# A change to a kernel

A Trainium2 kernel in raw Bass for eight cores. Each change is traced through the code before it is run; then its result is given, and at the end why.

## The inputs

From the reference program:

~~~python
D_MODEL = 1024
BATCH = 8
SEQ = 4096
DEPTH = 1
PLE_DIM = 256
MIX_WIDTH = D_MODEL
SSM_WIDTH = MIX_WIDTH // 2
POOL_WIDTH = MIX_WIDTH - SSM_WIDTH
SSM_GROUP = 16
SSM_GROUPS = SSM_WIDTH // SSM_GROUP
SSM_STATE = 64
POOL_WINDOWS = (2, 4, 8, 16)
POOL_GROUPS = len(POOL_WINDOWS)
POOL_GROUP_WIDTH = POOL_WIDTH // POOL_GROUPS
POOL_PAD = max(POOL_WINDOWS)
D_FF = 2816
FFN_RES = 0.5
EPS = 1e-6
DT_MIN = 1e-3
DT_MAX = 1e-1
def setup_inputs(seed: int = 0) -> dict:
    key = jax.random.key(seed)
    ks = iter(jax.random.split(key, 48))
    f32 = jnp.float32
    def nrm(shape, scale):
        return jax.random.normal(next(ks), shape, f32) * scale
    def gain(shape):
        return 1.0 + nrm(shape, 0.02)
    x = nrm((BATCH, SEQ, D_MODEL), 1.0)
    p = nrm((DEPTH, BATCH, SEQ, PLE_DIM), 1.0)
    ffn1_norm = gain((DEPTH, D_MODEL))
    ffn1_w1 = nrm((DEPTH, D_MODEL, D_FF), D_MODEL ** -0.5)
    ffn1_w3 = nrm((DEPTH, D_MODEL, D_FF), D_MODEL ** -0.5)
    ffn1_w2 = nrm((DEPTH, D_FF, D_MODEL), D_FF ** -0.5)
    mix_norm = gain((DEPTH, D_MODEL))
    w_in = nrm((DEPTH, D_MODEL, MIX_WIDTH), D_MODEL ** -0.5)
    a_re = -0.5 + nrm((DEPTH, SSM_GROUPS, SSM_STATE), 0.01)
    a_im = math.pi * jnp.arange(SSM_STATE, dtype=f32)[None, None, :] + nrm((DEPTH, SSM_GROUPS, SSM_STATE), 0.01)
    log_dt = jax.random.uniform(next(ks), (DEPTH, SSM_GROUPS), f32, math.log(DT_MIN), math.log(DT_MAX))
    b_re = nrm((DEPTH, SSM_GROUPS, SSM_STATE, SSM_GROUP), (2 * SSM_GROUP) ** -0.5)
    b_im = nrm((DEPTH, SSM_GROUPS, SSM_STATE, SSM_GROUP), (2 * SSM_GROUP) ** -0.5)
    c_re = nrm((DEPTH, SSM_GROUPS, SSM_GROUP, SSM_STATE), (2 * SSM_STATE) ** -0.5)
    c_im = nrm((DEPTH, SSM_GROUPS, SSM_GROUP, SSM_STATE), (2 * SSM_STATE) ** -0.5)
    d_skip = nrm((DEPTH, SSM_WIDTH), 1.0)
    w_glu = nrm((DEPTH, SSM_WIDTH, SSM_WIDTH), SSM_WIDTH ** -0.5)
    b_glu = nrm((DEPTH, SSM_WIDTH), 0.01)
    w_pool = nrm((DEPTH, POOL_GROUPS, POOL_GROUP_WIDTH, POOL_GROUP_WIDTH), POOL_GROUP_WIDTH ** -0.5)
    pool_scale = gain((DEPTH, POOL_WIDTH))
    ssm_out_norm = gain((DEPTH, SSM_WIDTH))
    pool_out_norm = gain((DEPTH, POOL_WIDTH))
    w_out = nrm((DEPTH, MIX_WIDTH, D_MODEL), MIX_WIDTH ** -0.5)
    ffn2_norm = gain((DEPTH, D_MODEL))
    ffn2_w1 = nrm((DEPTH, D_MODEL, D_FF), D_MODEL ** -0.5)
    ffn2_w3 = nrm((DEPTH, D_MODEL, D_FF), D_MODEL ** -0.5)
    ffn2_w2 = nrm((DEPTH, D_FF, D_MODEL), D_FF ** -0.5)
    ple_gate_norm = gain((DEPTH, D_MODEL))
    w_ple_gate = nrm((DEPTH, D_MODEL, D_MODEL), D_MODEL ** -0.5)
    w_ple_proj = nrm((DEPTH, PLE_DIM, D_MODEL), PLE_DIM ** -0.5)
    ple_norm = gain((DEPTH, D_MODEL))
    final_norm = gain((D_MODEL,))
    return {'x': x, 'p': p,
            'ffn1_norm': ffn1_norm, 'ffn1_w1': ffn1_w1, 'ffn1_w3': ffn1_w3, 'ffn1_w2': ffn1_w2,
            'mix_norm': mix_norm, 'w_in': w_in,
            'a_re': a_re, 'a_im': a_im, 'log_dt': log_dt, 'b_re': b_re, 'b_im': b_im,
            'c_re': c_re, 'c_im': c_im, 'd_skip': d_skip, 'w_glu': w_glu, 'b_glu': b_glu,
            'w_pool': w_pool, 'pool_scale': pool_scale,
            'ssm_out_norm': ssm_out_norm, 'pool_out_norm': pool_out_norm, 'w_out': w_out,
            'ffn2_norm': ffn2_norm, 'ffn2_w1': ffn2_w1, 'ffn2_w3': ffn2_w3, 'ffn2_w2': ffn2_w2,
            'ple_gate_norm': ple_gate_norm, 'w_ple_gate': w_ple_gate, 'w_ple_proj': w_ple_proj,
            'ple_norm': ple_norm, 'final_norm': final_norm}
~~~

## The kernel

This version passes the check below. Parts that the changes do not touch are left out, as marked.

~~~python
import math
from contextlib import ExitStack
import numpy as np
import concourse.bass as bass
import concourse.mybir as mybir
from concourse.bass_utils import run_bass_kernel_spmd
F32 = mybir.dt.float32
BF16 = mybir.dt.bfloat16
I32 = mybir.dt.int32
AF = mybir.ActivationFunctionType
ALU = mybir.AluOpType
D = 1024
SEQ = 4096
W = 512
# ... lines 15 to 36 left out
BPOS = {n: i for i, n in enumerate(BLOCKS)}
def build_program(n_win=NWIN):
    nc = bass.Bass("TRN2", target_bir_lowering=False, dynamic_dma_scratch_size=4096)
    def din(name, shape, dt=F32):
        return nc.dram_tensor(name, list(shape), dt, kind="ExternalInput").ap()
    x = din("x", [NWIN, 128, 8, W])
    pin = din("p", [NWIN, 128, 2, W])
    wpack = din("wpack", [len(BLOCKS), 128, 2, HALF])
    wpool_d = din("wpool", [128, 512])
    cols_d = din("cols", [128, 64])
    dcol_d = din("dcol", [128, 32])
    s5a_d = din("s5a", [128, 3, 16])
    s5b_d = din("s5b", [128, 2, 16, 16])
    s5c_d = din("s5c", [128, 2, 16, 16])
    ident_d = din("ident", [128, 128])
    cmask_d = din("cmask", [128, 128])
    pcorr_d = din("pcorr", [128, 4, 16])
    out = nc.dram_tensor("out", [NWIN, 128, 8, W], F32, kind="ExternalOutput").ap()
    scratch = nc.dram_tensor("wscratch", [len(BLOCKS), 128, SLOT], BF16, kind="Internal").ap()
    ffns = [(0, 1), (1, 1)]
    for i in range(n_win):
        ffns.append((i, 2))
# ... lines 59 to 70 stand in the diff
        rm_nr[("mix", w)] = len(rm_nr) + 1
        hm_nr[("mix", w)] = 8 * len(hm_nr)
        number(*[("P", w, mt) for mt in range(4)])
        number(*[("Z", w, s) for s in range(8)])
        number(("U", w, 0), ("U", w, 1))
        number(*[("V", w, q4) for q4 in range(4)])
    def number_x(xw):
        number_sum(("x", xw))
        rf_nr[("x", xw)] = len(rf_nr) + 1
    def number_embed(v):
        number(*[("E", v, mt) for mt in range(8)])
        number_sum(("e", v))
    def number_ple_norm(v):
        number_sum(("ple", v))
        rm_nr[("ple", v)] = len(rm_nr) + 1
        hm_nr[("gate", v)] = 8 * len(hm_nr)
    def number_fin(v):
        number_sum(("fin", v))
        rm_nr[("fin", v)] = len(rm_nr) + 1
    def number_back(w, v=None):
# ... lines 91 to 106 left out
        number_sum(("f2", w))
        rf_nr[("f2", w)] = len(rf_nr) + 1
    LAST = n_win - 1
# ... lines 110 to 131 left out
    def phase(f, w, side):
        n0 = len(loads)
# ... lines 134 to 139 left out
        phases.append((f, w, range(n0, len(loads))))
# ... lines 141 to 151 left out
    load_nr = {key: n for n, key in enumerate(loads)}
    direct = [key for key in loads[0:19]] + [("win_pool", 0), ("win_ssm", 0)]
    direct_nr = {key: b for b, key in enumerate(direct)}
    slot_level, level = {}, [0] * NSLOT
    for n, key in enumerate(loads):
        if key not in direct_nr:
            level[n % NSLOT] += 16
        slot_level[key] = level[n % NSLOT]
    with ExitStack() as st:
        def sb(name, shape, dt):
            return st.enter_context(nc.sbuf_tensor("sb_" + name, list(shape), dt))
        def sem(name):
            return st.enter_context(nc.semaphore(name))
# ... lines 165 to 182 left out
        sqF = sb("sqF", [128, 8, W], BF16)
# ... lines 184 to 213 left out
        sqM = hnM
# ... lines 215 to 227 left out
        sm = vpf[:, 0:640].rearrange("p (a c) -> p a c", a=40)
        smi = vpf[:, 640:656].bitcast(I32)
        pw = vpf[:, 656:944].rearrange("p (k r g) -> p k r g", k=9, r=2)
        bbar = vpf[:, 944:1456].rearrange("p (a g c) -> p a g c", a=2, g=16)
        TE = vpf[:, 1456:1968].rearrange("p (c g) -> p c g", g=16)
        plf = pooled[:].rearrange("p a b -> p (a b)").bitcast(F32)
        s5b = plf[:, 0:512].rearrange("p (a g c) -> p a g c", a=2, g=16)
        s5c = plf[:, 512:1024].rearrange("p (a g c) -> p a g c", a=2, g=16)
        gtmp = Uf[:, 0:128]
        are, aim, ldt = s5a[:, 0, :], s5a[:, 1, :], s5a[:, 2, :]
        def S(i):
            return sm[:, i, :]
        f_full = sem("f_full")
        silu_done = sem("silu_done")
        hid_done = sem("hid_done")
        d_done = sem("d_done")
        d_sq = sem("d_sq")
        hnF_ready = sem("hnF_ready")
# ... lines 246 to 251 stand in the diff
        rt_M = sem("rt_M")
        rt_E = sem("rt_E")
        const_in = sem("const_in")
        const_ok = sem("const_ok")
        wpool_in = sem("wpool_in")
        p_in = sem("p_in")
        w_cast = [sem("w_cast%d" % b) for b in range(len(BLOCKS))]
        w_in = [sem("w_in%d" % s) for s in range(NSLOT)]
        stage_in = [sem("stage_in%d" % t) for t in range(3)]
        cast_done = sem("cast_done")
        x_back = [sem("x_back%d" % k) for k in range(8)]
        out_done = [sem("out_done%d" % k) for k in range(8)]
        xr_in = [sem("xr_in%d" % s) for s in range(4)]
        x_sq = sem("x_sq")
        pro_act = sem("pro_act")
        pro_dve = sem("pro_dve")
        rt_ready = sem("rt_ready")
        dve_step = sem("dve_step")
# ... lines 270 to 279 left out
        o_sq = sem("o_sq")
# ... lines 281 to 285 left out
        def bank(key):
            return psum[:, 4 + tiles[key] % 3, :]
        def bankb(key):
            return psb[:, 4 + tiles[key] % 3, :]
        def full(key):
            return m_full, tiles[key] + 1
        def freed(key):
            return m_free[tiles[key] % 3], tiles[key] // 3 + 1
        def sum_full(key):
            return s_full, sums[key] + 1
        def up_bank(m, second):
            return psum[:, 2 * (m % 2) + second, :]
        def dn_bank(dt_):
            return psum[:, dt_ % 4, :]
        def up_full(q, m, second):
            return f_full, 52 * q + 2 * m + second + 1
        def dn_full(q, dt_):
            return f_full, 52 * q + 44 + dt_ + 1
# ... lines 304 to 307 left out
                return cast_done, 2 * direct_nr[key] + 2
            return w_in[load_nr[key] % NSLOT], slot_level[key]
        def used_up(key):
            name, w = key
            if name[0] == "f":
                q = fq[(w, int(name[1]))]
                return up_full(q, 2 * int(name[5:]) + 1, 1) if name[3:5] == "up" else dn_full(q, int(name[5:]))
            last = {"win_ssm": ("Z", w, 7), "win_pool": ("P", w, 3), "glu": ("G", w, 3), "wout0": ("O", w, 3), "wout1": ("O", w, 7),
                    "gate0": ("g", w, 3), "gate1": ("g", w, 7), "proj": ("E", w, 7)}
            return full(last[name])
        @block.tensor
        def tensor_program(pe):
            def begin(key):
                t = tiles[key]
                if t >= 3:
                    pe.wait_ge(m_free[t % 3], t // 3)
            def begin_sum(key):
                if sums[key] > 0:
# ... lines 326 to 331 stand in the diff
                ins.then_inc(m_full, 1)
            def ffn(w, f, side):
                q = fq[(w, f)]
                for m in range(NM):
                    next(side, None)
                    blk = ("f%d_up%d" % (f, m // 2), w)
                    if m % 2 == 0:
                        pe.wait_ge(*loaded(blk))
                    for second in range(2):
                        if m >= 2:
                            pe.wait_ge(hid_done, NM * q + m - 1)
                        elif q > 0:
                            pe.wait_ge(d_done, 8 * (q - 1) + 4 + 2 * m + second + 1)
                        for k in range(8):
                            if m == 0 and second == 0:
                                pe.wait_ge(hnF_ready, 8 * q + k + 1)
                            o = (((m % 2) * 2 + second) * 8 + k) * 128
                            ins = pe.matmul(up_bank(m, second), lhsT=slot_of(blk)[:, o:o + 128], rhs=hnF[:, k, :], start=k == 0, stop=k == 7)
                        ins.then_inc(f_full, 1)
                for dt_ in range(8):
                    next(side, None)
                    blk = ("f%d_dn%d" % (f, dt_), w)
                    pe.wait_ge(*loaded(blk))
                    if dt_ == 0:
                        pe.wait_ge(silu_done, NM * q + 21)
                    elif dt_ >= 4:
                        pe.wait_ge(d_done, 8 * q + dt_ - 3)
                    for k in range(NM):
                        if dt_ == 0 and k >= 20:
                            pe.wait_ge(hid_done, NM * q + k + 1)
                        ins = pe.matmul(dn_bank(dt_), lhsT=slot_of(blk)[:, k * 128:(k + 1) * 128], rhs=hid[:, k, :], start=k == 0, stop=k == NM - 1)
                    ins.then_inc(f_full, 1)
                for _ in side:
# ... lines 365 to 382 left out
            def turn(w, kc):
                if kc == 0:
                    for qq in range(4):
                        pe.wait_ge(*freed(("Y", w, qq)))
                key = ("T", w, kc)
                begin(key)
                for t in range(8):
                    for ph in range(2):
                        hp = slice(ph * 64, ph * 64 + 64)
                        ins = pe.transpose(bankb(key)[hp, t * 64:(t + 1) * 64], Y2[hp, t, kc * 64:(kc + 1) * 64], identb[hp, hp])
                ins.then_inc(m_full, 1)
            def pool_out(w, gi):
                if gi == 0:
                    if w == 0:
                        pe.wait_ge(wpool_in, 16)
                    pe.wait_ge(pool_ready, w + 1)
                key = ("W", w, gi)
                begin(key)
                pe.matmul(bank(key), lhsT=wpool[:, gi * 128:(gi + 1) * 128], rhs=pooled[:, gi, :], start=True, stop=True).then_inc(m_full, 1)
            def sum_pool_out(w):
                begin_sum(("pool", w))
                for k in range(4):
                    pe.wait_ge(*freed(("W", w, k)))
# ... lines 406 to 416 stand in the diff
                    pe.wait_ge(*loaded(blk))
                if m == 0:
                    pe.wait_ge(hnM_ready, hm_nr[("gate", v)] + 8)
                begin(("g", v, m))
                product(("g", v, m), lambda k: slot_of(blk)[:, ((m % 4) * 8 + k) * 128:((m % 4) * 8 + k + 1) * 128], hnM, 8)
            def sum_fin(v):
                begin_sum(("fin", v))
                for k in range(8):
                    pe.wait_ge(fin_sq, 8 * v + k + 1)
                    ins = add_up(sqF, k, 8)
                ins.then_inc(s_full, 1)
            def ssm_gate(w, mt):
                if mt == 0:
                    pe.wait_ge(*loaded(("glu", w)))
                    for kc in range(4):
                        pe.wait_ge(*freed(("T", w, kc)))
                begin(("G", w, mt))
                product(("G", w, mt), lambda k: slot_of(("glu", w))[:, (mt * 4 + k) * 128:(mt * 4 + k + 1) * 128], ysb, 4)
            def sum_ssm(w):
                begin_sum(("ssm", w))
                for k in range(4):
                    pe.wait_ge(yg_sq, 4 * w + k + 1)
                    ins = add_up(sqM, k, 4)
                ins.then_inc(s_full, 1)
            def mix_out(w, m):
                blk = ("wout%d" % (m // 4), w)
                if m % 4 == 0:
                    pe.wait_ge(*loaded(blk))
                if m == 0:
                    pe.wait_ge(yn, 8 * w + 8)
# ... lines 447 to 463 stand in the diff
                key = ("Z", w, s)
                begin(key)
                for k in range(8):
                    ins = pe.matmul(bank(key)[0:64, :], lhsT=hnM[:, k, s:W:8], rhs=slot_of(("win_ssm", w))[:, k * 512:(k + 1) * 512], start=k == 0, stop=k == 7)
                ins.then_inc(m_full, 1)
            def chunk_in(w, gb):
                if gb == 0:
                    for s in range(8):
                        pe.wait_ge(*freed(("Z", w, s)))
                key = ("U", w, gb)
                begin(key)
                for gg in range(16):
                    g = gb * 16 + gg
                    ins = pe.transpose(bankb(key)[:, gg * 64:(gg + 1) * 64], Z2f[:, g * 128:(g + 1) * 128], identb[0:64, 0:64])
                ins.then_inc(m_full, 1)
            def chunk_state(w, q4):
                if q4 == 0:
                    if w == 0:
                        pe.wait_ge(rt_ready, 32)
                        for g in (29, 30, 31):
                            pe.wait_ge(*freed(("PT", g)))
                    for gb in range(2):
                        pe.wait_ge(*freed(("U", w, gb)))
                key = ("V", w, q4)
                begin(key)
                ri = q4 // 2
                for half in range(2):
                    for g8 in range(8):
                        g = half * 16 + (q4 % 2) * 8 + g8
                        ins = pe.matmul(bank(key)[half * 64:(half + 1) * 64, g8 * 64:(g8 + 1) * 64], lhsT=PT[:, g, ri * 64:(ri + 1) * 64],
                                        rhs=U[:, g, :], start=True, stop=True)
                ins.then_inc(m_full, 1)
            def pool_in(w, mt):
                if mt == 0:
                    pe.wait_ge(*loaded(("win_pool", w)))
                    pe.wait_ge(hnM_ready, hm_nr[("mix", w)] + 8)
# ... lines 500 to 505 stand in the diff
                    ins = add_up(sqF, k, 8)
                ins.then_inc(s_full, 1)
            def embed(v, mt):
                if mt == 0:
                    pe.wait_ge(p_in, 16 * (v + 1))
                    pe.wait_ge(*loaded(("proj", v)))
# ... lines 512 to 522 stand in the diff
                sum_x(1)
                yield
                yield
                pe.wait_ge(pro_dve, 4)
                for g in range(32):
                    gp = g % 16
                    hs = slice((g // 16) * 64, (g // 16) * 64 + 64)
                    key = ("PT", g)
                    begin(key)
                    pe.transpose(bank(key)[:, 0:64], Pr[hs, gp, :], ident[hs, hs])
                    pe.transpose(bank(key)[:, 64:128], Pi[hs, gp, :], ident[hs, hs]).then_inc(m_full, 1)
                    if g % 6 == 5 or g == 31:
                        yield
                yield
                yield
                pe.wait_ge(pro_dve, 5)
                for g in range(32):
                    gp = g % 16
                    hs = slice((g // 16) * 64, (g // 16) * 64 + 64)
# ... lines 542 to 547 left out
            def front_back(w):
# ... lines 549 to 573 left out
                for _ in range(4):
# ... lines 575 to 607 left out
            def front(i):
                w, xw = i + 1, i + 2
# ... lines 610 to 612 left out
                for _ in range(3):
# ... lines 614 to 635 left out
                sum_x(xw)
# ... lines 637 to 689 left out
            def last_embeds():
# ... lines 691 to 703 left out
                for _ in range(3):
# ... lines 705 to 707 left out
                for _ in range(3):
# ... lines 709 to 729 left out
        def scalar_program(act):
            def square(dst, src, sem_):
                act.activation(out=dst, in_=src, func=AF.Square, bias=0.0, scale=1.0).then_inc(sem_, 1)
            def root(key, dst, sem_, inv_n):
# ... lines 734 to 736 left out
                act.wait_ge(s_free, sums[key] + 1)
                act.activation(out=dst[:], in_=dst[:], func=AF.Exp, bias=0.0, scale=-0.5).then_inc(sem_, 1)
                nc.scalar.preload_act_table_set("silu_and_others")
            def read_out(key, dst, src):
                act.wait_ge(*full(key))
                act.copy(out=dst, in_=src).then_inc(m_free[tiles[key] % 3], 1)
            def ffn(w, f, side):
                q = fq[(w, f)]
# ... lines 745 to 750 left out
                for dt_ in range(8):
                    next(side, None)
                    act.wait_ge(d_done, 8 * q + dt_ + 1)
                    square(sqF[:, dt_, :], hT[:, w % 2, dt_, :], d_sq)
                for _ in side:
                    pass
            def gelu_sq(w, qq):
                act.wait_ge(*full(("Y", w, qq)))
                if qq >= 2:
                    act.wait_ge(*freed(("Y", w, qq - 2)))
# ... lines 761 to 765 left out
            def pool_scaled(w, gi):
# ... lines 767 to 769 left out
                act.activation(out=sqF[:, gi, :], in_=bank(key), func=AF.Square, bias=0.0, scale=pscw[:, gi:gi + 1]).then_inc(m_free[tiles[key] % 3], 1)
            def ple_tanh(v, m):
# ... lines 772 to 775 left out
                act.activation(out=tb[:, m % 4, :], in_=bank(key), func=AF.Tanh, bias=0.0, scale=0.5).then_inc(m_free[tiles[key] % 3], 1)
            def fin_square(v, m):
                act.wait_ge(e_added, 8 * v + m + 1)
                square(sqF[:, m, :], hT[:, v % 2, m, :], fin_sq)
            def ssm_tanh(w, mt):
                key = ("G", w, mt)
                act.wait_ge(*full(key))
                act.activation(out=tb[:, mt, :], in_=bank(key), func=AF.Tanh, bias=bglu2[:, mt:mt + 1], scale=0.25).then_inc(m_free[tiles[key] % 3], 1)
            def ssm_square(w, k):
                act.wait_ge(yg, 4 * w + k + 1)
                square(sqM[:, k, :], yf[:, k, :], yg_sq)
            def out_square(w, m):
                act.wait_ge(*freed(("O", w, m)))
                square(sqM[:, m, :], hT[:, w % 2, m, :], o_sq)
# ... lines 790 to 793 left out
            def reload(xw, *ks):
                for k in ks:
                    if xw >= 2:
                        act.wait_ge(out_done[k], 16 * (xw - 1))
                    act.dma_start(out=hT[:, xw % 2, k, :], in_=x[xw, :, k, :]).then_inc(x_back[k], 16)
            def embed(v, mt):
                key = ("E", v, mt)
                act.wait_ge(*full(key))
                act.activation(out=e_bf[:, mt, :], in_=bank(key), func=AF.Copy, bias=0.0, scale=ple2[:, mt:mt + 1])
                square(sqF[:, mt, :], bank(key), m_free[tiles[key] % 3])
# ... lines 804 to 827 left out
            def x_square(k):
                act.wait_ge(xr_in[k % 4], 16 * (1 + k // 4))
                square(sqF[:, k, :], xr[:, k % 4, :], x_sq)
# ... lines 831 to 853 left out
            def front_back(w):
                root(("mix", w), rstdM, rt_M, 1.0 / D)
# ... lines 856 to 887 left out
                for _ in range(4):
# ... lines 889 to 927 left out
                root(("f2", w), rstdF, rt_F, 1.0 / D)
            def front(i):
                w, xw = i + 1, i + 2
                yield
                root(("mix", w), rstdM, rt_M, 1.0 / D)
                for _ in range(4):
# ... lines 934 to 955 left out
                root(("x", xw), rstdF, rt_F, 1.0 / D)
# ... lines 957 to 963 left out
            def back(w):
# ... lines 965 to 969 left out
                root(("ple", v), rstdM, rt_M, 1.0 / D)
# ... lines 971 to 985 left out
                act.wait_ge(*freed(("Y", w, 2)))
                act.wait_ge(*freed(("Y", w, 3)))
# ... lines 988 to 1043 left out
                root(("f2", w), rstdF, rt_F, 1.0 / D)
# ... lines 1045 to 1047 left out
            def last_embeds():
                v = LAST - 1
                root(("ple", v), rstdM, rt_M, 1.0 / D)
# ... lines 1051 to 1099 left out
            for k in range(8):
                act.wait_ge(x_back[k], 16)
                square(sqF[:, k, :], hT[:, 0, k, :], x_sq)
# ... lines 1103 to 1112 left out
            root(("ple", LAST), rstdM, rt_M, 1.0 / D)
# ... lines 1114 to 1117 left out
            for m in range(4, 8):
                fin_square(LAST, m)
            root(("fin", LAST), rstdM, rt_M, 1.0 / D)
            store(LAST, *range(8))
            for k in range(8):
                act.wait_ge(out_done[k], 16 * n_win)
        @block.vector
        def vector_program(dve):
            steps = [0]
            def step(ins):
                steps[0] += 1
                ins.then_inc(dve_step, 1)
                dve.wait_ge(dve_step, steps[0])
            def tt(o, a, b, op):
                return dve.tensor_tensor(out=o, in0=a, in1=b, op=op)
            def ts(o, a, s1, s2, op0, op1=None):
                if s2 is None:
                    return dve.tensor_scalar(out=o, in0=a, scalar1=s1, scalar2=None, op0=op0)
# ... lines 1136 to 1141 stand in the diff
                    next(side, None)
                    dve.wait_ge(silu_done, NM * q + m + 1)
                    dve.wait_ge(*up_full(q, m, 1))
                    tt(hid[:, m, :], silu_t[:, m % 2, :], up_bank(m, 1), ALU.mult).then_inc(hid_done, 1)
                for dt_ in range(8):
                    next(side, None)
                    dve.wait_ge(*dn_full(q, dt_))
                    if f == 1:
# ... lines 1150 to 1155 stand in the diff
                dve.wait_ge(pro_act, 5)
                angle(0.25)
                dve.wait_ge(pro_act, 6)
                a_r, a_i = pw[:, 1, 0, :], pw[:, 1, 1, :]
                step(tt(a_r, S(3), S(5), ALU.mult))
                step(tt(a_i, S(3), S(4), ALU.mult))
                step(dve.memset(pw[:, 0, 0, :], 1.0))
                step(dve.memset(pw[:, 0, 1, :], 0.0))
                yield
                def mul2(o, a, b, c, d, op):
                    step(tt(S(6), a, b, ALU.mult))
                    step(tt(S(7), c, d, ALU.mult))
                    step(tt(o, S(6), S(7), op))
                for k in range(2, 9):
                    pr, pi_, qr, qi = pw[:, k - 1, 0, :], pw[:, k - 1, 1, :], pw[:, k, 0, :], pw[:, k, 1, :]
                    mul2(qr, pr, a_r, pi_, a_i, ALU.subtract)
                    mul2(qi, pr, a_i, pi_, a_r, ALU.add)
                    if k % 3 == 2:
                        yield
                mul2(S(6), are, are, aim, aim, ALU.add)
                step(dve.reciprocal(out=S(8), in_=S(6)))
                step(ts(S(9), a_r, -1.0, None, ALU.add))
                mul2(S(6), S(9), are, a_i, aim, ALU.add)
# ... lines 1179 to 1183 left out
                mul2(S(6), p8r, p8r, p8i, p8i, ALU.add)
# ... lines 1185 to 1192 left out
                for L in (1, 2, 4, 8, 16, 32):
# ... lines 1194 to 1202 left out
                    step(tt(di, di, TE[:, 0:L, :], ALU.add))
# ... lines 1204 to 1208 left out
                def cmul(o_r, o_i, xr_, xi_, yr, yi, t):
# ... lines 1210 to 1214 left out
                    return tt(o_i, o_i, t, ALU.add)
# ... lines 1216 to 1239 left out
                for g4 in range(4):
# ... lines 1241 to 1248 left out
                    ins = tt(Pi[:, gs, :], Tc[2], Tc[3], ALU.add)
# ... lines 1250 to 1256 left out
                for g in range(32):
# ... lines 1258 to 1261 left out
                    tt(gtmp, bank(key)[:, 0:128], cmask[:], ALU.mult).then_inc(m_free[tiles[key] % 3], 1)
                    dve.wait_ge(*freed(key))
                    dve.scalar_tensor_tensor(out=RTt[:, g, :], in0=ident[:], scalar=dcol[:, g:g + 1], in1=gtmp,
                                             op0=ALU.mult, op1=ALU.add).then_inc(rt_ready, 1)
# ... lines 1266 to 1276 left out
            def gelu_cubic(w, qq):
# ... lines 1278 to 1280 left out
                dve.scalar_tensor_tensor(out=g1, in0=g1, scalar=1.0 / 0.044715, in1=bank(key), op0=ALU.add, op1=ALU.mult).then_inc(g_cubic, 1)
            def gelu_out(w, qq):
# ... lines 1283 to 1285 left out
                for gg in range(4):
                    ins = dve.scalar_tensor_tensor(out=yo[:, gg, :, :], in0=tb[:, 2 + qq % 2, gg * 128:(gg + 1) * 128].rearrange("p (t c) -> p t c", t=8),
                                                   scalar=1.0, in1=bank(key)[:, gg * 128:(gg + 1) * 128].rearrange("p (t c) -> p t c", t=8),
                                                   op0=ALU.add, op1=ALU.mult)
                ins.then_inc(m_free[tiles[key] % 3], 1)
            def turned(w, kc):
                key = ("T", w, kc)
                dve.wait_ge(*full(key))
                dve.tensor_copy(out=ysb[:, kc, :].rearrange("p (c t) -> p t c", t=8),
                                in_=bankb(key)[:, 0:512].rearrange("p (t c) -> p t c", t=8)).then_inc(m_free[tiles[key] % 3], 1)
            def gate_norm(v, *ks):
                if ks[0] == 0:
                    dve.wait_ge(rt_M, rm_nr[("ple", v)])
                for k in ks:
                    scaled(hnM[:, k, :], hT[:, v % 2, k, :], cols[:, C_GATE + k:C_GATE + k + 1], rstdM).then_inc(hnM_ready, 1)
            def gated(v, m):
                dve.wait_ge(*freed(("g", v, m)))
                dve.scalar_tensor_tensor(out=tb[:, m % 4, :], in0=tb[:, m % 4, :], scalar=1.0, in1=e_bf[:, m, :],
                                         op0=ALU.add, op1=ALU.mult).then_inc(eg, 1)
# ... lines 1305 to 1314 left out
            def ssm_gated(w, mt):
                if mt == 0:
                    dve.wait_ge(yn, 8 * w + 4)
                dve.wait_ge(*freed(("G", w, mt)))
                dve.scalar_tensor_tensor(out=yf[:, mt, :], in0=tb[:, mt, :], scalar=1.0, in1=ysb[:, mt, :],
                                         op0=ALU.add, op1=ALU.mult).then_inc(yg, 1)
# ... lines 1321 to 1324 left out
            def mixed_in(w, m):
# ... lines 1326 to 1328 left out
                tt(h, h, bank(key), ALU.add).then_inc(m_free[tiles[key] % 3], 1)
            def ffn2_norm(w, k):
                if k == 0:
                    dve.wait_ge(rt_F, rf_nr[("f2", w)])
                scaled(hnF[:, k, :], hT[:, w % 2, k, :], cols[:, C_FFN2 + k:C_FFN2 + k + 1], rstdF).then_inc(hnF_ready, 1)
            def mix_norm(w, *ks):
                if ks[0] == 0:
                    dve.wait_ge(rt_M, rm_nr[("mix", w)])
                for k in ks:
                    scaled(hnM[:, k, :], hT[:, w % 2, k, :], cols[:, C_MIX + k:C_MIX + k + 1], rstdM).then_inc(hnM_ready, 1)
            def x_norm(xw, k):
                if k == 0:
                    dve.wait_ge(rt_F, rf_nr[("x", xw)])
                dve.wait_ge(xr_in[k % 4], 16 * (4 * (xw - 1) + 3 + k // 4))
                scaled(hnF[:, k, :], xr[:, k % 4, :], cols[:, C_FFN1 + k:C_FFN1 + k + 1], rstdF).then_inc(hnF_ready, 1)
            def scan_in(w, part):
                if part == 0:
                    for q4 in range(4):
                        dve.wait_ge(*freed(("V", w, q4)))
                    tt(Wd[:, :, 0:16], Er, VV[:, :, 0:16], ALU.mult)
                    tt(tq1, Ei, VV[:, :, 16:32], ALU.mult)
                elif part == 1:
                    tt(Wd[:, :, 16:32], Er, VV[:, :, 16:32], ALU.mult)
                    step(tt(tq2, Ei, VV[:, :, 0:16], ALU.mult))
                else:
                    tt(Wd[:, :, 0:16], Wd[:, :, 0:16], tq1, ALU.subtract)
                    step(tt(Wd[:, :, 16:32], Wd[:, :, 16:32], tq2, ALU.add))
            def scan(r0, r1):
                if r0 == 0:
                    dve.tensor_copy(out=Sabf[:, :, 0], in_=Wc[:])
                for r in range(r0, r1):
                    gp = r % 16
                    ins = dve.tensor_tensor_scan(out=VV[:, :, r], data0=rho[:, gp:gp + 1].to_broadcast([128, 64]), data1=Wd[:, :, r],
                                                 initial=Wc[:, r:r + 1], op0=ALU.mult, op1=ALU.add)
                if r1 == 32:
                    step(ins)
            def scan_out(part):
                if part == 0:
                    tt(Wd[:, :, 0:16], Er, VV[:, :, 0:16], ALU.mult)
                    tt(tq1, Ei, VV[:, :, 16:32], ALU.mult)
                elif part == 1:
                    tt(Wd[:, :, 16:32], Er, VV[:, :, 16:32], ALU.mult)
                    step(tt(tq2, Ei, VV[:, :, 0:16], ALU.mult))
                elif part == 2:
                    tt(Wd[:, :, 0:16], Wd[:, :, 0:16], tq1, ALU.add)
# ... lines 1374 to 1377 left out
            def pool_sums(w, gi):
                wdw, v, L = POOLW[gi], vpool[:, gi, :], 528
                if gi == 0:
                    dve.wait_ge(hnM_ready, hm_nr[("mix", w)] + 8)
                    for mt in range(4):
                        dve.wait_ge(*freed(("P", w, mt)))
                    dve.wait_ge(halo, w + 1)
                step(tt(tA[:, 1:L], v[:, 1:L], v[:, 0:L - 1], ALU.add))
                cur = tA
                if wdw >= 4:
                    step(tt(tB[:, 3:L], tA[:, 3:L], tA[:, 1:L - 2], ALU.add))
                    cur = tB
                if wdw >= 8:
                    step(tt(tA[:, 7:L], tB[:, 7:L], tB[:, 3:L - 4], ALU.add))
                    cur = tA
                if wdw >= 16:
                    step(tt(tB[:, 15:L], tA[:, 15:L], tA[:, 7:L - 8], ALU.add))
                    cur = tB
                if w == 0:
                    step(tt(cur[:, 16:32], cur[:, 16:32], pcorr[:, gi, :], ALU.mult))
                ins = dve.scalar_tensor_tensor(out=pooled[:, gi, :], in0=v[:, 16:L], scalar=-float(wdw), in1=cur[:, 16:L], op0=ALU.mult, op1=ALU.add)
                if gi < 3:
                    step(ins)
                else:
                    ins.then_inc(pool_ready, 1)
# ... lines 1403 to 1408 stand in the diff
                mix_norm(w, 4, 5, 6, 7)
                yield
                yield
                for gi in range(4):
                    pool_sums(w, gi)
                    yield
                yield
                yield
                scan_in(w, 0)
                scan_in(w, 1)
                scan_in(w, 2)
                yield
                scan(0, 16)
                yield
                scan(16, 32)
                scan_out(0)
                yield
                scan_out(1)
# ... lines 1427 to 1437 left out
                turned(w, 0)
                turned(w, 1)
                yield
                turned(w, 2)
                turned(w, 3)
                yield
                pool_norm(w)
                yield
                ssm_gated(w, 0)
                ssm_gated(w, 1)
                yield
                ssm_gated(w, 2)
                ssm_gated(w, 3)
                yield
                yield
                yield
                ssm_norm(w)
                yield
# ... lines 1456 to 1468 stand in the diff
                yield
                mix_norm(w, 2, 3, 4)
                yield
                mix_norm(w, 5, 6, 7)
                yield
                yield
# ... lines 1475 to 1487 stand in the diff
                    yield
                for k in range(8):
                    x_norm(xw, k)
                    yield
# ... lines 1492 to 1497 stand in the diff
                yield
                gelu_out(w, 1)
                gelu_cubic(w, 2)
                gate_norm(v, 0, 1)
                yield
                gelu_out(w, 2)
                gelu_cubic(w, 3)
                gate_norm(v, 2, 3)
                yield
                gelu_out(w, 3)
                gate_norm(v, 4, 5)
                yield
                turned(w, 0)
                turned(w, 1)
                gate_norm(v, 6, 7)
                yield
                turned(w, 2)
                turned(w, 3)
                yield
                pool_norm(w)
                for m in (0, 2, 4, 6):
                    gated(v, m)
                    gated(v, m + 1)
                    yield
                yield
                ssm_gated(w, 0)
                ssm_gated(w, 1)
                yield
                ssm_gated(w, 2)
                ssm_gated(w, 3)
                yield
                finish(v, 0, 1, 2)
                yield
                ssm_norm(w)
                yield
                mixed_in(w, 0)
                mixed_in(w, 1)
                finish(v, 3, 4)
# ... lines 1536 to 1561 stand in the diff
                    gated(v, m)
                    gated(v, m + 1)
                    yield
                for _ in range(3):
                    yield
# ... lines 1567 to 1572 stand in the diff
            for gi, wdw in enumerate(POOLW):
                ts(pscw[:, gi:gi + 1], cols[:, C_PSCALE + gi:C_PSCALE + gi + 1], 1.0 / wdw, None, ALU.mult)
            ts(ssmn4, cols[:, C_SSMN:C_SSMN + 4], 0.25, None, ALU.mult)
            ts(bglu2, cols[:, C_BGLU:C_BGLU + 4], 0.5, None, ALU.mult)
            ts(ple2, cols[:, C_PLE:C_PLE + 8], 0.5, None, ALU.mult)
            dve.tensor_copy(out=identb[:], in_=ident[:]).then_inc(const_ok, 1)
            dve.wait_ge(pro_act, 1)
            step(tt(S(1), are, S(0), ALU.mult))
            tt(S(2), aim, S(0), ALU.mult).then_inc(pro_dve, 1)
            dve.wait_ge(pro_dve, 1)
            def angle(extra):
                step(ts(S(30), S(2), 1.0 / (2 * math.pi), 8.5 + extra, ALU.mult, ALU.add))
                step(dve.tensor_copy(out=smi, in_=S(30)))
                step(dve.tensor_copy(out=S(31), in_=smi))
                step(tt(S(30), S(30), S(31), ALU.subtract))
                step(ts(S(31), S(30), 0.0, None, ALU.is_lt))
                tt(S(30), S(30), S(31), ALU.add).then_inc(pro_dve, 1)
            angle(0.0)
            for k in range(8):
                if k == 0:
                    dve.wait_ge(rt_F, 1)
                scaled(hnF[:, k, :], hT[:, 0, k, :], cols[:, C_FFN1 + k:C_FFN1 + k + 1], rstdF).then_inc(hnF_ready, 1)
            ffn(0, 1, prologue())
            ffn(1, 1, front_back(0))
            for i in range(LAST - 1):
                ffn(i, 2, front(i))
# ... lines 1599 to 1604 stand in the diff
            finish(LAST, *range(8))
        @block.gpsimd
        def pool_program(pool):
            steps = [0]
            def step(ins):
                steps[0] += 1
                ins.then_inc(pool_step, 1)
                pool.wait_ge(pool_step, steps[0])
            def cast(*names):
                for name in names:
                    n, half = SIZE[name], SIZE[name] // 2
                    src = wpack[BPOS[name], :, :, 0:half]
                    dst = scratch[BPOS[name], :, 0:n].rearrange("p (a c) -> p a c", c=half)
                    pool.dma_start(out=dst, in_=src).then_inc(w_cast[BPOS[name]], 16)
            def add_embedding(v):
                for m in range(8):
                    t, h = tb[:, m % 4, :], hT[:, v % 2, m, :]
                    pool.wait_ge(eg, 8 * v + m + 1)
# ... lines 1623 to 1625 left out
                    pool.tensor_tensor(out=h, in0=h, in1=t, op=ALU.add).then_inc(e_added, 1)
            def load_p(v):
                pool.dma_start(out=pT[:], in_=pin[v]).then_inc(p_in, 16)
            def x_squares(xw):
                pool.wait_ge(*sum_full(("mix", xw - 1)))
                for k in range(8):
                    pool.wait_ge(xr_in[k % 4], 16 * (4 * (xw - 1) + 1 + k // 4))
                    pool.tensor_tensor(out=sqF[:, k, :], in0=xr[:, k % 4, :], in1=xr[:, k % 4, :], op=ALU.mult).then_inc(x_sq, 1)
# ... lines 1634 to 1649 left out
        def sync_program(sp):
            first = set()
            def load(key):
# ... lines 1653 to 1666 left out
                if name not in first:
                    first.add(name)
                    sp.wait_ge(w_cast[BPOS[name]], 16)
                sp.dma_start(out=wslots[:, n % NSLOT, 0:SIZE[name]], in_=scratch[BPOS[name], :, 0:SIZE[name]]).then_inc(w_in[n % NSLOT], 16)
            def ring(xw, r, *cs):
                for c in cs:
                    if r == 0 and c == 0 and xw > 1:
                        sp.wait_ge(*full(("O", xw - 2, 7)))
                    if r == 1 or r == 2:
                        sp.wait_ge(x_sq, 8 * xw + 4 * (r - 1) + c + 1)
                    if r == 3:
                        sp.wait_ge(hnF_ready, 8 * fq[(xw, 1)] + c + 1)
                    k = (r % 2) * 4 + c
                    sp.dma_start(out=xr[:, c, :], in_=x[xw, :, k, :]).then_inc(xr_in[c], 16)
            for dst, src in ((cols[:], cols_d), (dcol[:], dcol_d), (ident[:], ident_d), (cmask[:], cmask_d),
                             (pcorr[:], pcorr_d), (s5a[:], s5a_d), (s5b, s5b_d), (s5c, s5c_d)):
                sp.dma_start(out=dst, in_=src).then_inc(const_in, 16)
            for f, w, names in phases:
                xw = 1 if (f, w) == (1, 0) else w + 2 if f == 2 and w + 2 < n_win else None
                if f == 2 and xw is not None:
                    ring(xw, 0, 0, 1, 2, 3)
                for n in names:
# ... lines 1689 to 1693 left out
                    elif xw is not None:
                        if key[0][3:] == "up4":
                            ring(xw, 1, 0, 1, 2, 3)
                        elif key[0][3:] == "up6":
                            ring(xw, 2, 0, 1, 2, 3)
                        elif key[0][3:] in ("dn4", "dn5", "dn6", "dn7"):
                            ring(xw, 3, int(key[0][5:]) - 4)
    return nc
def _host_layout(inputs):
# ... lines 1703 to 1739 left out
    for gi, wdw in enumerate((2, 4, 8, 16)):
# ... lines 1741 to 1761 left out
    for nm, key in (("wout", "w_out"), ("gate", "w_ple_gate")):
# ... lines 1763 to 1792 left out
~~~

## The check

Each version is built for the chip and then run in the instruction-level simulator with its race detector on. The run must end, and the outputs must be finite and agree with the reference within bounds. A version can fail by a data race, a semaphore race, a deadlock, NaN or inf, wrong values, a read of memory that it has not written, or a refusal by the build. The simulator fills memory that was never written with NaN and refuses most reads of bytes that still belong to an earlier tile.

## Change 1, to the kernel above

~~~diff
--- before.py
+++ after.py
@@ -59,12 +59,14 @@
         if 1 <= i + 1 and i + 2 < n_win:
             ffns.append((i + 2, 1))
     fq = {key: q for q, key in enumerate(ffns)}
-    tiles, sums = {}, {}
+    tiles, sums, pair_nr = {}, {}, {}
     def number(*keys):
         for key in keys:
             tiles[key] = len(tiles)
     def number_sum(key):
         sums[key] = len(sums)
+        if key[0] in ("mix", "ple", "e", "f2") or (key[0] == "x" and key[1] > 1):
+            pair_nr[key] = 4 * len(pair_nr)
     rm_nr, rf_nr, hm_nr = {}, {}, {}
     def number_front(w):
         number_sum(("mix", w))
@@ -246,6 +248,7 @@
         hnM_ready = sem("hnM_ready")
         m_full = sem("m_full")
         m_free = [sem("m_free%d" % b) for b in range(3)]
+        pair_done = sem("pair_done")
         s_full = sem("s_full")
         s_free = sem("s_free")
         rt_F = sem("rt_F")
@@ -326,6 +329,13 @@
                     pe.wait_ge(s_free, sums[key])
             def add_up(src, k, n):
                 return pe.matmul(psum[:, 7, :], lhsT=onesb[:], rhs=src[:, k, :], start=k == 0, stop=k == n - 1)
+            def add_up_pairs(key, src):
+                begin_sum(key)
+                for j in range(4):
+                    pe.wait_ge(pair_done, pair_nr[key] + j + 1)
+                    ins = add_up(src, 2 * j, 7)
+                    if j == 3:
+                        ins.then_inc(s_full, 1)
             def product(key, lhs, rhs, n):
                 for k in range(n):
                     ins = pe.matmul(bank(key), lhsT=lhs(k), rhs=rhs[:, k, :], start=k == 0, stop=k == n - 1)
@@ -406,11 +416,7 @@
                     ins = add_up(sqF, k, 4)
                 ins.then_inc(s_full, 1)
             def sum_ple(v):
-                begin_sum(("ple", v))
-                pe.wait_ge(d_sq, 8 * fq[(v, 2)] + 8)
-                for k in range(8):
-                    ins = add_up(sqF, k, 8)
-                ins.then_inc(s_full, 1)
+                add_up_pairs(("ple", v), sqF)
             def ple_gate(v, m):
                 blk = ("gate%d" % (m // 4), v)
                 if m % 4 == 0:
@@ -447,17 +453,9 @@
                 begin(("O", w, m))
                 product(("O", w, m), lambda k: slot_of(blk)[:, ((m % 4) * 8 + k) * 128:((m % 4) * 8 + k + 1) * 128], yT, 8)
             def sum_mixed(w):
-                begin_sum(("f2", w))
-                for k in range(8):
-                    pe.wait_ge(o_sq, 8 * w + k + 1)
-                    ins = add_up(sqM, k, 8)
-                ins.then_inc(s_full, 1)
+                add_up_pairs(("f2", w), sqM)
             def sum_mix(w):
-                begin_sum(("mix", w))
-                pe.wait_ge(d_sq, 8 * fq[(w, 1)] + 8)
-                for k in range(8):
-                    ins = add_up(sqF, k, 8)
-                ins.then_inc(s_full, 1)
+                add_up_pairs(("mix", w), sqF)
             def ssm_in(w, s):
                 if s == 0:
                     pe.wait_ge(*loaded(("win_ssm", w)))
@@ -500,6 +498,9 @@
                 begin(("P", w, mt))
                 product(("P", w, mt), lambda k: slot_of(("win_pool", w))[:, (mt * 8 + k) * 128:(mt * 8 + k + 1) * 128], hnM, 8)
             def sum_x(xw):
+                if xw > 1:
+                    add_up_pairs(("x", xw), sqF)
+                    return
                 begin_sum(("x", xw))
                 for k in range(8):
                     pe.wait_ge(x_sq, 8 * xw + k + 1)
@@ -512,11 +513,7 @@
                 begin(("E", v, mt))
                 product(("E", v, mt), lambda k: slot_of(("proj", v))[:, (mt * 2 + k) * 128:(mt * 2 + k + 1) * 128], pT, 2)
             def sum_embed(v):
-                begin_sum(("e", v))
-                for mt in range(8):
-                    pe.wait_ge(*freed(("E", v, mt)))
-                    ins = add_up(sqF, mt, 8)
-                ins.then_inc(s_full, 1)
+                add_up_pairs(("e", v), sqF)
             def prologue():
                 for _ in range(10):
                     yield
@@ -1136,6 +1133,21 @@
                 return dve.tensor_scalar(out=o, in0=a, scalar1=s1, scalar2=s2, op0=op0, op1=op1)
             def scaled(dst, src, gain, rstd):
                 return dve.scalar_tensor_tensor(out=dst, in0=src, scalar=gain, in1=rstd[:], op0=ALU.mult, op1=ALU.mult)
+            def add_pair(src, j):
+                tt(src[:, 2 * j, :], src[:, 2 * j, :], src[:, 2 * j + 1, :], ALU.add).then_inc(pair_done, 1)
+            def last_pair(w, f):
+                dve.wait_ge(d_sq, 8 * fq[(w, f)] + 8)
+                add_pair(sqF, 3)
+            def embed_pair(v, j):
+                dve.wait_ge(*freed(("E", v, 2 * j)))
+                dve.wait_ge(*freed(("E", v, 2 * j + 1)))
+                add_pair(sqF, j)
+            def out_pair(w, j):
+                dve.wait_ge(o_sq, 8 * w + 2 * j + 2)
+                add_pair(sqM, j)
+            def x_pair(xw, j):
+                dve.wait_ge(x_sq, 8 * xw + 2 * j + 2)
+                add_pair(sqF, j)
             def ffn(w, f, side):
                 q = fq[(w, f)]
                 for m in range(NM):
@@ -1150,6 +1162,9 @@
                         dve.wait_ge(x_back[dt_], 16 * (w + 1))
                     h = hT[:, w % 2, dt_, :]
                     dve.scalar_tensor_tensor(out=h, in0=dn_bank(dt_), scalar=0.5, in1=h, op0=ALU.mult, op1=ALU.add).then_inc(d_done, 1)
+                    if dt_ in (2, 4, 6):
+                        dve.wait_ge(d_sq, 8 * q + dt_)
+                        add_pair(sqF, dt_ // 2 - 1)
                 for _ in side:
                     pass
             def prologue():
@@ -1403,6 +1418,7 @@
                     dve.wait_ge(pool_ready, w + 1)
                     dve.tensor_copy(out=vpool[:, :, 0:16], in_=vpool[:, :, 512:528]).then_inc(halo, 1)
             def front_back(w):
+                last_pair(w, 1)
                 yield
                 mix_norm(w, 0, 1, 2, 3)
                 yield
@@ -1456,13 +1472,18 @@
                 for m in (0, 2, 4):
                     mixed_in(w, m)
                     mixed_in(w, m + 1)
+                    if m > 0:
+                        out_pair(w, m // 2 - 1)
                     yield
                 mixed_in(w, 6)
                 mixed_in(w, 7)
+                out_pair(w, 2)
+                out_pair(w, 3)
                 for k in range(8):
                     ffn2_norm(w, k)
             def front(i):
                 w, xw = i + 1, i + 2
+                last_pair(w, 1)
                 yield
                 yield
                 mix_norm(w, 0, 1)
@@ -1475,13 +1496,18 @@
                 for gi in range(4):
                     pool_sums(w, gi)
                     yield
-                yield
-                yield
+                for j in (0, 2):
+                    x_pair(xw, j)
+                    x_pair(xw, j + 1)
+                    yield
                 for part in range(3):
                     scan_in(w, part)
-                    yield
-                for r0, r1 in ((0, 11), (11, 22), (22, 32)):
+                    if part == 2:
+                        embed_pair(i, 0)
+                    yield
+                for j, (r0, r1) in enumerate(((0, 11), (11, 22), (22, 32))):
                     scan(r0, r1)
+                    embed_pair(i, j + 1)
                     yield
                 for part in range(4):
                     scan_out(part)
@@ -1492,6 +1518,7 @@
             def back(w):
                 v = w - 1
                 gelu_cubic(w, 0)
+                last_pair(v, 2)
                 yield
                 gelu_out(w, 0)
                 gelu_cubic(w, 1)
@@ -1536,26 +1563,34 @@
                 yield
                 mixed_in(w, 2)
                 mixed_in(w, 3)
+                out_pair(w, 0)
                 finish(v, 5, 6)
                 yield
                 mixed_in(w, 4)
                 mixed_in(w, 5)
+                out_pair(w, 1)
                 finish(v, 7)
                 yield
                 mixed_in(w, 6)
                 mixed_in(w, 7)
-                yield
-                for _ in range(2):
-                    yield
+                out_pair(w, 2)
+                yield
+                out_pair(w, 3)
+                yield
+                yield
                 for k in range(8):
                     ffn2_norm(w, k)
                     yield
             def last_embeds():
                 v = LAST - 1
+                last_pair(v, 2)
                 yield
                 for k in (0, 2, 4, 6):
                     gate_norm(v, k, k + 1)
-                    yield
+                    if k > 0:
+                        embed_pair(v, k // 2 - 1)
+                    yield
+                embed_pair(v, 3)
                 yield
                 yield
                 for m in (0, 2, 4, 6):
@@ -1567,6 +1602,12 @@
                 finish(v, 0, 1, 2, 3)
                 yield
                 finish(v, 4, 5, 6, 7)
+                yield
+                yield
+                yield
+                for j in range(4):
+                    embed_pair(v + 1, j)
+                    yield
             dve.memset(Wc[:], 0.0)
             dve.wait_ge(const_in, 128)
             dve.memset(onesb[:], 1.0)
@@ -1599,6 +1640,7 @@
                 ffn(i + 2, 1, back(i + 1))
             ffn(LAST - 1, 2, front_back(LAST))
             ffn(LAST, 2, last_embeds())
+            last_pair(LAST, 2)
             gate_norm(LAST, *range(8))
             for m in range(8):
                 gated(LAST, m)
~~~

### Trace

1. The hunks in order.
- `pair_nr` numbers "mix", "ple", "e", "f2" and "x" with xw > 1, four per key, in `number_sum` order.
- New semaphore `pair_done`.
- `add_up_pairs`: PE, PSUM bank 7, source slots 0, 2, 4, 6.
- `sum_ple`, `sum_mixed`, `sum_mix`, `sum_x` (xw > 1) and `sum_embed` use it; their waits on `d_sq`, `o_sq`, `x_sq` and freed E go.
- Vector helpers `add_pair`, `last_pair`, `embed_pair`, `out_pair`, `x_pair`: in-place bf16 adds in `sqF` or `sqM`.
- Vector `ffn`: `add_pair(sqF, ...)` at dt_ 2, 4, 6.
- `front_back`, `front`, `back`, `last_embeds` and the tail place the other pairs.

2. Is the new sum well formed? `add_up(src, 2 * j, 7)` passes k = 0, 2, 4, 6; `start=k == 0` fires at 0 and `stop=k == n - 1` at 6. Four matmuls into bank 7, 512 fp32, one group. `s_full` rises once, at j = 3, as before. The shape closes.

3. Is the add legal? `tensor_tensor` with two bf16 SBUF inputs over all 128 partitions, output equal to in0. Both inputs start at partition 0, so the Trainium skill's VectorE page on two Vector instructions has no quadrant mismatch to warn of. Input and output coincide exactly, and each pair touches slots of its own, so no add reads another add's result.

4. Are the squares ready before each add? `ffn` at dt_ = 2 waits `d_sq` for 8q + 2, slots 0 and 1; at 4, slots 2 and 3; at 6, slots 4 and 5. `last_pair` waits 8q + 8. `out_pair(w, j)` waits `o_sq` 8w + 2j + 2, `x_pair` likewise on `x_sq`, and `embed_pair` on both freed E tiles. Every producer is waited for.

5. Can a later writer of `sqF` overtake an add? A writer that was safe before follows completion of the PE sum. PE now starts that sum's matmuls only after `pair_done`, so if `pair_done` really counts this key's pairs, the adds come earlier too. All rests on that count.

6. Does the order of `pair_done` increments on the Vector queue match `pair_nr`? The increments carry no key, so the order must be identical. `front`, as the side of an `ffn` with 22 up trips and 8 down trips: steps 0 and 1, norms at 2 to 4, 5 empty, pool sums at 6 to 9, `x_pair` at 10 and 11, `scan_in` at 12 to 14 with `embed_pair` 0 at 14, scans at 15 to 17 with pairs 1 to 3, `scan_out` at 18 to 21, `x_norm` at 22 to 29. All pairs end before dt_ = 0. The order is mix, x, e, then ple.

7. `back`: `last_pair` at step 0, gelu and gate to 6, gated at 7 to 10, 11 empty, `ssm_gated` at 12 and 13, finish at 14, `ssm_norm` at 15, `mixed_in` at 16 to 19, `out_pair` 0 to 3 at steps 17, 18, 19, 20. Again before the down loop at step 22. `last_embeds`: embed pairs of v at 2 to 5; those of v + 1 at 18 to 21. Both fit.

8. `front_back` is the remaining side, used in `ffn(1, 1, ...)` and `ffn(LAST - 1, 2, ...)`. Steps: 0 `last_pair`, 1 and 2 `mix_norm`, 3 empty, 4 to 7 `pool_sums`, 8 and 9 empty, 10 `scan_in`, 11 `scan(0, 16)`, 12 `scan(16, 32)`, 13 `scan_out(1)`. Then 11 lines are left out; let them contain Y yields. `turned` 0 and 1 at 13 + Y, 2 and 3 at 14 + Y, `pool_norm` 15 + Y, `ssm_gated` 16 + Y and 17 + Y, two empty, `ssm_norm` 20 + Y, `mixed_in` 0 and 1 at 21 + Y, `out_pair(w, 0)` at 22 + Y, `out_pair(w, 1)` at 23 + Y, and pairs 2 and 3 at 24 + Y.

9. Where does that fall against the down loop? Trip dt_ takes side step 22 + dt_, then its own add. The add at dt_ = 2 follows step 24. With any Y of at least 1, `out_pair` 3 comes at step 25 or later, after `add_pair(sqF, 0)` of the running `ffn`. Those lines must hold the rest of the scan output and the gelu stages of four Y tiles, so some yields are expected; Y = 5 would end at step 29, the last down trip, like `front` and `back`. The exact Y is not printed.

10. The numbers for `ffn(1, 1, front_back(0))`. PE sums ("f2", 0) in this side and ("mix", 1) in `front(0)`, the next `ffn`; `begin_sum` counts in `sums` order, so f2 comes first. `pair_nr`: ("mix", 0) = 0, x of window 1 excluded, ("f2", 0) = 4, ("mix", 1) = 8. PE waits for 5, 6, 7, 8 before sqM slots 0, 2, 4, 6.

11. Vector increments with Y = 5: 1 to 4 are mix 0. dt_ = 2 gives 5 from `sqF` pair 0 of mix 1. dt_ = 4 (step 26, `mixed_in` 0 and 1) gives 6 from `sqF` pair 1. Step 27 gives 7, `out_pair` 0. Step 28 gives 8, `out_pair` 1, and the body of dt_ = 6 gives 9. Step 29 gives 10 and 11, `out_pair` 2 and 3. So PE's wait for 8 is met before `out_pair` 2 or 3 exists.

12. Does another wait protect PE? `sum_mixed` lost its `o_sq` waits. PE must have issued ("O", 0, 7), whose `begin` waits for its bank, freed by `mixed_in` 4 at step 28. That orders nothing about slots 4 and 6 of `sqM`. PE may read `sqM[:, 4, :]` and `sqM[:, 6, :]` while ScalarE's `out_square` or the Vector add writes them. `begin_sum` waits only for `s_free` of earlier sums. The access is unordered.

13. Smaller Y still breaks it: with Y = 1, `out_pair` 2 and 3 come at step 25, after increment 5 + 2 = 7 from `sqF` pair 0; PE's wait for 8 is then met by `out_pair` 2, and slot 6 is read without `out_pair` 3.

14. Does a deadlock come first? At dt_ = 2 Vector waits for ScalarE's squares 0 and 1, whose `d_done` it already gave. At the last step of `front_back`, `ffn2_norm` already waited for the whole chain through `rt_F`. No cycle shows. All `pair_done` increments come from one in-order engine, so the semaphore itself is not raced.

15. Weighing: `sqM` is `hnM`, already written, so no NaN is expected. The misnumbered `pair_done` in `front_back` leaves PE reads of `sqM` unordered with ScalarE and Vector writes, and the race detector should report this before values are compared; wrong values are the second candidate. The forecast is a data race in the first `front_back`.

Verdict before the run: it fails with a data race (chance of passing: 6 in 100).

### Result

The version failed with a data race.

~~~text
RaceCondition: Single-core race (core 0)
READ(sb_hnM) without proper synchronization with prior op WRITE(sb_hnM) which is DVE instruction #523, but this READ is only synchronized with DVE instructions through #521.
Prior Instruction I-20042 : DVE TensorTensor out=[dt.bfloat16@sb_hnM_set+1024:[[4096, 128], [1, 512]]] in=[dt.bfloat16@sb_hnM_set+1024:[[4096, 128], [1, 512]], dt.bfloat16@sb_hnM_set+1536:[[4096, 128], [1, 512]]] op=AluOpType.add  update:S[pair_done]++1
Current Instruction I-2021 :  PE Matmult out=[dt.float32@psum_set+3584:[[4096, 128], [1, 512]]] in=[dt.bfloat16@sb_hnM_set+1024:[[4096, 128], [1, 512]], dt.bfloat16@sb_onesb_set:[[128, 128], [1, 128]]] start_tensor_calc=False stop_tensor_calc=False tile_size=(128, 128) tile_position=(0, 0) 
~~~

## Trying a fix

Steps 10 to 12 found it. PE's read at `sb_hnM` offset 1024, slot 2, waits for 6, met by `sqF` pair 1; `out_pair(w, 1)`, DVE #523, is uncovered beyond #521, likely `mixed_in(w, 4)`. Pairs of `sqM` need their own semaphore and numbering, which also mends `front_back(LAST)`.

~~~diff
--- before.py
+++ after.py
@@ -67,5 +67,5 @@
         sums[key] = len(sums)
         if key[0] in ("mix", "ple", "e", "f2") or (key[0] == "x" and key[1] > 1):
-            pair_nr[key] = 4 * len(pair_nr)
+            pair_nr[key] = 4 * sum((other[0] == "f2") == (key[0] == "f2") for other in pair_nr)
     rm_nr, rf_nr, hm_nr = {}, {}, {}
     def number_front(w):
@@ -250,4 +250,5 @@
         m_free = [sem("m_free%d" % b) for b in range(3)]
         pair_done = sem("pair_done")
+        out_pair_done = sem("out_pair_done")
         s_full = sem("s_full")
         s_free = sem("s_free")
@@ -333,5 +334,5 @@
                 begin_sum(key)
                 for j in range(4):
-                    pe.wait_ge(pair_done, pair_nr[key] + j + 1)
+                    pe.wait_ge(out_pair_done if key[0] == "f2" else pair_done, pair_nr[key] + j + 1)
                     ins = add_up(src, 2 * j, 7)
                     if j == 3:
@@ -1134,6 +1135,6 @@
             def scaled(dst, src, gain, rstd):
                 return dve.scalar_tensor_tensor(out=dst, in0=src, scalar=gain, in1=rstd[:], op0=ALU.mult, op1=ALU.mult)
-            def add_pair(src, j):
-                tt(src[:, 2 * j, :], src[:, 2 * j, :], src[:, 2 * j + 1, :], ALU.add).then_inc(pair_done, 1)
+            def add_pair(src, j, sem_=pair_done):
+                tt(src[:, 2 * j, :], src[:, 2 * j, :], src[:, 2 * j + 1, :], ALU.add).then_inc(sem_, 1)
             def last_pair(w, f):
                 dve.wait_ge(d_sq, 8 * fq[(w, f)] + 8)
@@ -1145,5 +1146,5 @@
             def out_pair(w, j):
                 dve.wait_ge(o_sq, 8 * w + 2 * j + 2)
-                add_pair(sqM, j)
+                add_pair(sqM, j, out_pair_done)
             def x_pair(xw, j):
                 dve.wait_ge(x_sq, 8 * xw + 2 * j + 2)
~~~

Each "f2" sum now counts only `out_pair` increments, four per window in order, whatever number of yields `front_back` holds. The `sqF` pairs keep the order mix, x, e, ple, and at the end ple before e for `LAST - 1`. One more semaphore should fit. The remaining risks are left-out numbering lines, a later unordered reuse of `sqF`, and bf16 rounding of the pair sums; none shows in the printed code. Chance of passing: 85 in 100.

The patched version passed the check.

The run confirms that a separate counter for the "f2" pairs clears the race; the patched version was not run on a chip. The patch cures the fault and gives up no pair add and no overlap. The cause's "met by `sqF` pair 1" rests on step 11's assumed Y = 5: with Y = 2 `sqF` pair 0 brings the count to 6, with 3 or 4 `out_pair` 0 does. The patch does not depend on Y.

## Why change 1 failed

The rule comes from the code: one counter without keys, raised by two interleaved sets of adds, serves thresholds that assume the `number_sum` order. A wait for at least a count cannot tell whose adds filled it. Before the change `sum_mixed` waited on `o_sq`, which only `out_square` raised, slot by slot.

A chip could be harmed: PE and Vector synchronise only through semaphores, so PE may sum a slot lacking its partner's square. Not run.

The trace in hindsight. Steps 8 to 12 decided it. Step 11's assumed Y = 5 agrees with the message in that slot 2 is early, but so does any Y from 2 to 4, since a foreign count then stands before `out_pair` 1 as well.

Step 12 named "`sqM[:, 4, :]` and `sqM[:, 6, :]`"; by step 11's own counts slot 2 is early too, since the wait for 6 is met before `out_pair` 1 gives 8, and step 12 missed it. Slot 0 is not early although the wait for 5 is met by a foreign count: the wait on `mixed_in` 4 that step 12 names comes after `out_pair` 0 on the Vector queue.

Step 13's conclusion holds, but its Y = 1 is not the case reported. With Y = 1, `out_pair` 0 at step 23 gives 5 and `out_pair` 1 at step 24 gives 6, so slot 2 is safe; trip 2's ffn add gives 7 and `out_pair` 2 gives 8, so slots 4 and 6 are early. Y rests on left-out lines.

To carry over. When several sums share one unkeyed counter, list every increment in the producer's real program order, side generator and host loop interleaved, and compare it with the numbered order for each pairing of loop and generator.
